# A change to a kernel

A Trainium2 kernel in raw Bass. Each change is traced through the code before it is run; then its result is given, and at the end why.

## The inputs

From the reference program:

~~~python
D_MODEL = 1024
BATCH = 1
SEQ = 256
DEPTH = 2
HEAD_DIM = 64
D_MIX = D_MODEL
SSM_WIDTH = D_MIX // 4
SSM_CH = 16
SSM_GROUPS = SSM_WIDTH // SSM_CH
SSM_STATE = 64
ATTN_HEADS = (D_MIX - SSM_WIDTH) // (2 * HEAD_DIM)
MLA_HEADS = ATTN_HEADS
MLA_NOPE = HEAD_DIM
MLA_ROPE = HEAD_DIM // 2
MLA_V = HEAD_DIM
MLA_Q_RANK = 192
MLA_KV_RANK = 128
NSA_HEADS = ATTN_HEADS
NSA_KV_HEADS = 2
NSA_REP = NSA_HEADS // NSA_KV_HEADS
NSA_DIM = HEAD_DIM
CMP_BLOCK = 32
CMP_STRIDE = 16
SEL_BLOCK = 64
SEL_TOPN = 8
WINDOW = 256
REL_BUCKETS = 32
REL_MAX_DIST = 128
XATTN_HEADS = 4
XATTN_DIM = D_MODEL // XATTN_HEADS
MEM_TOKENS = 256
FF_DENSE = 2816
N_EXPERTS = 8
TOP_K = 2
FF_EXPERT = 3584
Q_BLOCK = 128
ROPE_THETA = 10000.0
EPS = 1e-6
NEG_INF = -1e30
FORCE = 1e9
N_DENSE = (DEPTH + 1) // 2
N_MOE = DEPTH // 2
MLA_WIDTH = MLA_HEADS * MLA_V
NSA_WIDTH = NSA_HEADS * NSA_DIM
IN_COLS = sum(IN_SPLITS)
kernel_name = "hymba_s5_mla_nsa_moe_trunk"
~~~

The reference program's inputs, by name, type and shape:

~~~text
x: float32 [1, 256, 1024]
mem: float32 [1, 256, 1024]
w_in: float32 [2, 1024, 1778]
w_out: float32 [2, 1024, 1024]
mix_norm: float32 [2, 1024]
out_norm: float32 [2, 1024]
ssm_a_re: float32 [2, 16, 64]
ssm_a_im: float32 [2, 16, 64]
ssm_b_re: float32 [2, 16, 64, 16]
ssm_b_im: float32 [2, 16, 64, 16]
ssm_c_re: float32 [2, 16, 16, 64]
ssm_c_im: float32 [2, 16, 16, 64]
ssm_d: float32 [2, 256]
ssm_log_dt: float32 [2, 16]
ssm_w_glu: float32 [2, 256, 256]
mla_q_norm: float32 [2, 192]
mla_w_uq: float32 [2, 192, 576]
mla_kv_norm: float32 [2, 128]
mla_w_ukv: float32 [2, 128, 768]
nsa_cmp_pe: float32 [2, 2, 32, 64]
nsa_cmp_w1: float32 [2, 2, 2048, 64]
nsa_cmp_w2: float32 [2, 2, 64, 64]
rel_bias: float32 [32, 6]
xattn_norm: float32 [2, 1024]
mem_norm: float32 [2, 1024]
xattn_wq: float32 [2, 1024, 1024]
xattn_wkv: float32 [2, 1024, 2048]
xattn_wo: float32 [2, 1024, 1024]
ffn_norm: float32 [2, 1024]
dense_w_gate: float32 [1, 1024, 2816]
dense_w_up: float32 [1, 1024, 2816]
dense_w_down: float32 [1, 2816, 1024]
moe_router: float32 [1, 1024, 8]
moe_w_gate: float32 [1, 8, 1024, 3584]
moe_w_up: float32 [1, 8, 1024, 3584]
moe_w_down: float32 [1, 8, 3584, 1024]
final_norm: float32 [1024]
~~~

## The kernel

This version passes the check below. Parts that the changes do not touch are left out, as marked.

~~~python
import math
from contextlib import ExitStack
import concourse.bass as bass
from concourse import mybir
import numpy as np
ALU = mybir.AluOpType
ACT = mybir.ActivationFunctionType
AX = mybir.AxisListType
F32 = mybir.dt.float32
F32R = mybir.dt.float32r
U32 = mybir.dt.uint32
I32 = mybir.dt.int32
P = 128
D = 1024
KD = D // P
T = 256
TT = T // P
# ... lines 18 to 26 left out
FD, FE = 2816, 3584
NE = 8
PIECE = 256
DENSE_PIECES, MOE_PIECES = FD // PIECE, FE // PIECE
# ... lines 31 to 33 left out
RING = 6
SLOT = 2048
COMMON = 27
DENSE_CHUNKS = 3 * DENSE_PIECES
MOE_CHUNKS = 3 * MOE_PIECES
LAYER_CHUNKS = COMMON + DENSE_CHUNKS
assert LAYER_CHUNKS % RING == 0 and MOE_CHUNKS % RING == 0
CHUNKS = LAYER_CHUNKS + COMMON + NE * MOE_CHUNKS
MOE_FIRST = LAYER_CHUNKS + COMMON
# ... lines 43 to 49 left out
C_MIX, C_OUT, C_XN, C_MEM, C_FFN = 0, 8, 16, 24, 32
# ... lines 51 to 130 left out
NAMES = [j[0] for j in JOBS]
assert len(set(NAMES)) == len(NAMES)
# ... lines 133 to 143 stand in the diff
    def __getitem__(self, name):
        return self.sems[name]
    def at(self, name, n):
        return self.turn * MOE_COUNTS[name] + n
def trunk(nc, x, mem, weights, lparams, consts, onehot, relb, fgain, out, scratch, biasline, routed, expert_out, mem_cols):
    with ExitStack() as ctx:
# ... lines 150 to 153 left out
        def over(name, shape, of, at=0):
            return nc.alloc_sbuf_tensor_at(name, shape, F32R, offset=place[of] + 4 * at)
        def sem(name):
            return ctx.enter_context(nc.semaphore(name))
        ring = sb("ring", [P, RING, SLOT])
        attn = sb("attn", [P, 3 * SLOT])
        h = sb("h", [P, TT, D])
        row = sb("row", [P, TT, D])
# ... lines 162 to 195 left out
        upper = over("upper", [P, 3, SLOT], "attn")
        lower = over("lower", [P, RING, SLOT], "ring")
# ... lines 198 to 210 left out
        flag = sb("flag", [1, 1], I32)
# ... lines 212 to 217 left out
        ident = cs("ident")
# ... lines 219 to 221 left out
        half = cs("half")
# ... lines 223 to 237 left out
        bigf = big[:, :, :, :].rearrange("p a b n -> p (a b n)")
# ... lines 239 to 259 left out
        ss = small[:, 0:8]
        rstd = small[:, 8:16]
# ... lines 262 to 272 left out
        ssh = small[:, 436:440]
# ... lines 274 to 278 left out
        banks = [ctx.enter_context(nc.psum_tensor(f"bank{i}", [P, 512], F32)) for i in range(8)]
        ob = [banks[5], banks[6]]
        yb = banks[7]
        landed = [sem(f"landed{i}") for i in range(RING)]
        weights_used = sem("weights_used")
# ... lines 284 to 287 left out
        cols_landed = sem("cols_landed")
        lp_landed = sem("lp_landed")
# ... lines 290 to 295 stand in the diff
        mem_kept = sem("mem_kept")
        mem_back = sem("mem_back")
# ... lines 298 to 347 left out
        route_pe = sem("route_pe")
        flag_ready = sem("flag_ready")
# ... lines 350 to 356 stand in the diff
        zeroed = sem("zeroed")
        def index(name):
# ... lines 359 to 369 left out
        def wait_tile(eng, l, name):
# ... lines 371 to 373 left out
            else:
                eng.wait_ge(weights_used, l * LAYER_CHUNKS + RING + c + 1)
# ... lines 376 to 380 left out
        def f32(ap):
            return ap.bitcast(F32)
# ... lines 383 to 392 left out
        def layer_chunk_upper(act, l, c):
            act.wait_ge(landed[c % RING], 16 * (LAYER_CHUNKS // RING * l + c // RING + 1))
            if c >= 2:
                before = c - 1 if c == MEM_FIRST else c - 2
                act.wait_ge(weights_used, l * LAYER_CHUNKS + RING + before + 1)
            elif l:
                act.wait_ge(weights_used, RING + LAYER_CHUNKS - 2 + c)
            act.activation(upper_slot(c), ring[:, c % RING, :], ACT.Copy).then_inc(wt_upper[l], 1)
        def layer_chunk_lower(dve, l, c):
            dve.wait_ge(wt_upper[l], c + 1)
            dve.tensor_tensor(lower[:, c % RING, :], ring[:, c % RING, :], f32(upper_slot(c)), ALU.subtract).then_inc(wt_split[l], 1)
        hr = bigf[:, 0:1024].rearrange("p (b t n) -> p b t n", b=2, t=TT)
        gs = bigf[:, 2048:3072].rearrange("p (b t n) -> p b t n", b=2, t=TT)
        def third(q):
            return (q + 2) % 3
        def upper_part(act, land, first, c, turns, used, base, done):
            q = first + c
            act.wait_ge(land[q % RING], 16 * (q // RING + 1 + turns))
            if base is not None:
                act.wait_ge(used, base)
            act.activation(upper[:, third(q), :], ring[:, q % RING, :], ACT.Copy).then_inc(done, 1)
# ... lines 414 to 417 left out
        def dense_pe(pe, last_rows, last_columns):
            f0 = COMMON
            def part(i, half, n):
# ... lines 421 to 445 left out
            def down(i, n, start=False, between=None):
# ... lines 447 to 459 left out
                ins.then_inc(weights_used, 1)
            def step(i, n, start=False, between=None):
                part(i + 1, 0, n + 1)
                turn(i, n)
                part(i + 1, 1, n + 1)
                down(i, n, start, between=between)
# ... lines 466 to 476 left out
            def last_down():
# ... lines 478 to 481 left out
                for nn in range(2):
                    for t in range(TT):
# ... lines 484 to 488 left out
                        ins.then_inc(weights_used if (nn, t) == (1, TT - 1) else dense_done, 1)
            return last_down
        lg = bigf[:, 3072:3088].rearrange("p (t e) -> p t e", t=TT)
        sel = bigf[:, 3088:3104].rearrange("p (t e) -> p t e", t=TT)
        comb = bigf[:, 3104:3120].rearrange("p (t e) -> p t e", t=TT)
        rank = bigf[:, 3120:3136].rearrange("p (t e) -> p t e", t=TT)
# ... lines 495 to 501 left out
        before = cs("before")
        ones = cs("ones")
        def route_on_pe(pe, last_rows, last_columns):
# ... lines 505 to 512 left out
            ins.then_inc(route_pe, 1)
            pe.wait_ge(route, 1)
            pe.matmul(banks[6][:, 0:16], before, sel16, start=True, stop=False, skip_group_check=True)
# ... lines 516 to 521 stand in the diff
        slot8 = bigf[:, 3200:3216].rearrange("p (t e) -> p t e", t=TT)
        over8 = bigf[:, 3216:3232].rearrange("p (t e) -> p t e", t=TT)
        base8 = bigf[:, 3232:3240]
        choice = bigf[:, 3264:3296].rearrange("p (t c e) -> p t c e", t=TT, c=2)
        picked = bigf[:, 3296:3328].rearrange("p (t c e) -> p t c e", t=TT, c=2)
        pos4 = bigf[:, 3328:3332]
        over4 = bigf[:, 3332:3336]
        src4 = bigf[:, 3336:3340]
        oh = xvf[:, 0:256].rearrange("p (t j) -> p t j", t=TT)
# ... lines 531 to 536 stand in the diff
                return upper[:, third(first + c), :], lower[:, (first + c) % RING, :]
            def part(i, half, buf, count):
                up, lo = operands(3 * i - 1 + half, count)
                for k in range(4):
                    w = slice(k * 512, (k + 1) * 512)
                    kk = 4 * half + k
                    ins = split_product(pe, banks[i % 2][:, :], xeu[buf][:, kk, :], xel[buf][:, kk, :], up[:, w], lo[:, w],
                                        half == 0 and k == 0, half == 1 and k == 3)
                ins.then_inc(used, 1)
            def turn(i, g):
# ... lines 547 to 549 left out
                ins.then_inc(m["htr"], 1)
            def down(i, g, start=False, stop=False, final=False, between=None):
                up, lo = operands(3 * i + 2 if final else 3 * i + 4, 3 * g + (3 if final else 5))
                pe.wait_ge(m["ht"], m.at("ht", g + 1))
# ... lines 554 to 561 left out
                ins.then_inc(used, 1)
            def gather_first():
                pe.wait_ge(row_ready[1], 4)
                pe.wait_ge(m["onehot"], m.at("onehot", 1))
                for k in range(KD):
# ... lines 567 to 569 left out
                    if k == KD // 2 - 1:
                        ins.then_inc(m["half"], 1)
                ins.then_inc(m["gathered"], 1)
            def turn_rows(e, buf, loads):
                pe.wait_ge(m[f"rows{buf}"], m.at(f"rows{buf}", 16 * loads))
                pe.wait_ge(m["xe"], m.at("xe", e))
                for k in range(KD):
                    ins = pe.transpose(banks[5 + k // 4][:, (k % 4) * P:(k % 4 + 1) * P], xr[:, buf, k * P:(k + 1) * P], ident)
                ins.then_inc(m["gathered"], 1)
            def turn_onehot():
                pe.wait_ge(m["onehot"], m.at("onehot", 2))
                for t in range(TT):
# ... lines 582 to 594 stand in the diff
                turn(i, g)
                part(i + 1, 1, after, 3 * g + 4)
                if start:
                    pe.wait_ge(m["y"], m.at("y", e + 1))
                down(i, g, start, stop, between=between)
            def expert(e, buf, loads=None):
                step(0, e, 0, buf, buf, start=True)
                step(1, e, 1, buf, buf)
                with pe.Fori(1, N // 2 - 1) as r:
# ... lines 604 to 609 left out
                if loads is not None:
                    step(0, e, N - 2, buf, buf)
                    pe.wait_ge(m["xe"], m.at("xe", e + 2))
# ... lines 613 to 617 left out
            for half in range(2):
                if half == 0:
                    pe.wait_ge(m["xe_half"], m.at("xe_half", 1))
                else:
                    pe.wait_ge(m["xe"], m.at("xe", 1))
                pe.wait_ge(m["split"], m.at("split", half + 1))
                up, lo = upper[:, third(first + half), :], lower[:, (first + half) % RING, :]
                for k in range(4):
                    w = slice(k * 512, (k + 1) * 512)
                    kk = 4 * half + k
                    ins = split_product(pe, banks[0][:, :], xeu[0][:, kk, :], xel[0][:, kk, :], up[:, w], lo[:, w],
                                        half == 0 and k == 0, half == 1 and k == 3)
                ins.then_inc(used, 1)
            with pe.Fori(0, NE // 2 - 1) as pair:
                expert(2 * pair, 0, pair + 1)
                expert(2 * pair + 1, 1, pair + 1)
# ... lines 634 to 640 stand in the diff
                if first and c == 0:
                    wait_tile(act, 0, "xp3")
                upper_part(act, landed, COMMON, c, r, weights_used,
                           (None if c == 0 else RING + COMMON) if first else RING + COMMON + c - 2 + 6 * r, upper_done)
            def silu(i, n):
                if isinstance(n, int) and n == 0:
                    act.wait_ge(rstd_ready[0], 5)
                for t in range(TT):
                    if t == 0:
                        act.wait_ge(gu_done, n + 1)
                    else:
                        act.wait_ge(weights_used, RING + COMMON + (2 if isinstance(n, int) and n == 0 else 3 * n + 1))
                    if not (isinstance(n, int) and n == 0):
                        act.wait_ge(hid_done, TT * (n - 1) + t + 1)
                    act.activation(gs[:, i % 2, t, :], banks[5 + t][:, 0:256], ACT.Silu,
                                   scale=rstd[:, t:t + 1]).then_inc(silu_done, 1)
            def copy_units(i, n):
                act.wait_ge(hT_tr, n + 1)
                if not (isinstance(n, int) and n < 2):
                    act.wait_ge(weights_used, RING + COMMON + 3 * n - 1)
                act.activation(htu[:, i % 2, :], banks[7][:, :], ACT.Copy).then_inc(units_upper, 1)
            def step(i, n, r=0, chunks=3):
                copy_units(i, n)
                up(3 * i + 5, r)
                silu(i + 1, n + 1)
                for c in range(1, chunks):
                    up(3 * i + 5 + c, r)
# ... lines 668 to 678 left out
            with act.Fori(1, e) as r:
# ... lines 680 to 683 left out
            next_trigonometry()
            step(1, 2 * e + 1, e)
# ... lines 686 to 692 stand in the diff
                           (None if c == 0 else base) if isinstance(e, int) and isinstance(r, int) and e == 0 and c < 3 else free,
                           m["upper"])
            def silu(i, g):
                act.wait_ge(used, base + (2 if isinstance(g, int) and g == 0 else 3 * g + 1))
                act.activation(gs[:, i % 2, 0, :], banks[i % 2][:, 0:256], ACT.Silu).then_inc(m["silu"], 1)
            def copy_units(i, g):
                act.wait_ge(m["htr"], m.at("htr", g + 1))
                act.activation(htu[:, i % 2, 0:256], banks[2][:, 0:256], ACT.Copy).then_inc(m["ht_up"], 1)
            def copy_onehot():
                act.wait_ge(m["oh_t"], m.at("oh_t", 1))
                act.activation(ohT, banks[7][:, 0:256], ACT.Copy).then_inc(m["oh"], 1)
            def gathered(e, buf):
                first_rows = isinstance(e, int) and e == 0
                if first_rows:
                    act.wait_ge(m["half"], m.at("half", 1))
                for k in range(KD):
                    if k == (KD // 2 if first_rows else 0):
                        act.wait_ge(m["gathered"], m.at("gathered", e + 1))
                    act.activation(xeu[buf][:, k, :], banks[5 + k // 4][:, (k % 4) * P:(k % 4 + 1) * P], ACT.Copy,
                                   scale=cols[:, C_FFN + k:C_FFN + k + 1]).then_inc(m["xe_up"], 1)
# ... lines 713 to 721 stand in the diff
                copy_units(i, g)
                up(c, e, r)
                silu(i + 1, g + 1)
                for j in range(1, chunks):
                    up(c + j, e, r)
            def expert(e, buf, more=True):
                step(0, e, 0)
                step(1, e, 1)
                with act.Fori(1, N // 2 - 1) as r:
                    step(0, e, 2 * r, r)
                    step(1, e, 2 * r + 1, r)
                if more:
                    gathered(e + 1, 1 - buf)
                    step(0, e, N - 2, c=3 * (N - 2) + 5)
                    step(1, e, N - 1, c=3 * (N - 1) + 5)
                    expert_rows(e, MOE_CHUNKS * e + 3 * N + 2)
                else:
# ... lines 739 to 744 stand in the diff
                wait_tile(act, 1, "xp3")
            else:
                act.wait_ge(used, base)
            up(0, 0)
            up(1, 0)
            features()
# ... lines 751 to 760 left out
        def dense_dve(dve, last_half, next_angles):
            def low(c, n=0):
                lower_part(dve, COMMON, c, upper_done, c + 1 + n, split_done)
            def product(i, n):
                for t in range(TT):
                    dve.wait_ge(silu_done, TT * n + t + 1)
                    if t == 0 and not (isinstance(n, int) and n < 2):
                        dve.wait_ge(hT_tr, n - 1)
                    dve.scalar_tensor_tensor(hr[:, i % 2, t, :], banks[5 + t][:, 256:512], rstd[:, t:t + 1], gs[:, i % 2, t, :],
                                             ALU.mult, ALU.mult).then_inc(hid_done, 1)
            def units(i, n):
                dve.wait_ge(units_upper, n + 1)
                dve.tensor_tensor(htl[:, i % 2, :], banks[7][:, :], f32(htu[:, i % 2, :]), ALU.subtract).then_inc(hT_done, 1)
            def step(i, n, r=0, chunks=3):
                units(i, n)
                low(3 * i + 5, 6 * r)
                product(i + 1, n + 1)
                for c in range(1, chunks):
                    low(3 * i + 5 + c, 6 * r)
# ... lines 780 to 798 left out
            for n in range(2):
                for t in range(TT):
                    if (n, t) == (1, TT - 1):
                        dve.wait_ge(weights_used, RING + LAYER_CHUNKS)
                    else:
                        dve.wait_ge(dense_done, 2 * n + t + 1)
                    hs = h[:, t, n * 512:(n + 1) * 512]
                    dve.tensor_tensor(hs, hs, banks[2 * t + n][:, :], ALU.add).then_inc(ffn_added, 1)
        def router_on_dve(dve):
            n = [0]
            def link(ins):
                n[0] += 1
                ins.then_inc(ar1, 1)
                dve.wait_ge(ar1, n[0])
# ... lines 813 to 816 left out
            def choose():
# ... lines 818 to 829 left out
                dve.tensor_tensor(sel, comb, oh1, ALU.add).then_inc(route, 1)
                dve.wait_ge(route_pe, 2)
                link(dve.tensor_copy(rank, banks[6][:, 0:16].rearrange("p (t e) -> p t e", t=TT)))
            def differences():
                dve.wait_ge(rstd_ready[1], 5)
                link(dve.tensor_tensor(wd[:, 0:2], top[:, :, 1], top[:, :, 0], ALU.subtract))
                dve.tensor_tensor(wd[:, 0:2], wd[:, 0:2], rstd[:, 0:2], ALU.mult).then_inc(route, 1)
# ... lines 837 to 839 left out
                dve.tensor_scalar(flag[0:1, 0:1], eight[0:1, 10:11], float(P) + 0.5, None, ALU.is_gt).then_inc(flag_ready, 1)
            def shares():
                dve.wait_ge(flag_ready, 1)
# ... lines 843 to 850 left out
        def moe_dve(dve, m, tile, first, choose, differences, shares):
            places = cs("iota")[:, tile * P:(tile + 1) * P]
# ... lines 853 to 856 left out
            def gathered(e, buf):
                for k in range(KD):
# ... lines 859 to 862 left out
                    if k == KD // 2 - 1 and isinstance(e, int) and e == 0:
                        ins.then_inc(m["xe_half"], 1)
                ins.then_inc(m["xe"], 1)
            def low(c, e, n=0):
                lower_part(dve, first, c, m["upper"], m.at("upper", MOE_CHUNKS * e + c + 1 + n), m["split"])
            def product(i, g):
                dve.wait_ge(m["silu"], m.at("silu", g + 1))
                dve.tensor_tensor(hr[:, i % 2, 0, :], gs[:, i % 2, 0, :], banks[i % 2][:, 256:512], ALU.mult).then_inc(m["hid"], 1)
            def units(i, g):
                dve.wait_ge(m["ht_up"], m.at("ht_up", g + 1))
                dve.tensor_tensor(htl[:, i % 2, 0:256], banks[2][:, 0:256], f32(htu[:, i % 2, 0:256]),
                                  ALU.subtract).then_inc(m["ht"], 1)
            def step(i, e, n, r=0, c=None, chunks=3):
                c = 3 * i + 5 if c is None else c
                g = N * e + n
                units(i, g)
                low(c, e, 6 * r)
                product(i + 1, g + 1)
# ... lines 881 to 892 stand in the diff
                with dve.Fori(1, N // 2 - 1) as r:
                    step(0, e, 2 * r, r)
                    step(1, e, 2 * r + 1, r)
                gathered(e + 1, 1 - buf)
                step(0, e, N - 2, c=3 * (N - 2) + 5)
                step(1, e, N - 1, c=3 * (N - 1) + 5)
# ... lines 899 to 921 stand in the diff
            differences()
            low(1, 0)
# ... lines 924 to 927 left out
            product(0, 0)
            low(4, 0)
            with dve.Fori(0, NE // 2 - 1) as pair:
                expert(2 * pair, 0)
# ... lines 932 to 939 stand in the diff
            def link(ins):
                n[0] += 1
                ins.then_inc(m["index"], 1)
                pool.wait_ge(m["index"], m.at("index", n[0]))
            def load(e):
                pool.dma_start(xr[:, e % 2, :], routed[e * P:(e + 1) * P, :]).then_inc(m[f"rows{e % 2}"], 16)
            pool.sem_inc(m["ye_free"], 1)
# ... lines 947 to 966 left out
            link(pool.tensor_scalar(src4, pos4, float((NE - 1) * P), None, ALU.min))
            link(pool.tensor_copy(from_slot[:, :], src4))
            assert n[0] == INDEX_STEPS
            for t in range(TT):
                for c in range(2):
                    j = 2 * t + c
                    pool.indirect_dma_start(routed[:, :], bass.IndirectOffsetOnAxis(ap=to_slot[:, j:j + 1], axis=0),
                                            row[:, t, :], None).then_inc(m["sent"], 16)
            pool.wait_ge(m["sent"], m.at("sent", 64))
# ... lines 976 to 983 stand in the diff
                if e + 3 < NE:
                    load(e + 3)
                pool.wait_ge(m["y"], m.at("y", e + 2))
                pool.dma_start(expert_out[e * P:(e + 1) * P, :], ye).then_inc(m["stored"], 16)
                pool.wait_ge(m["stored"], m.at("stored", 16 * (e + 1)))
                pool.sem_inc(m["ye_free"], 1)
            for j in range(4):
                pool.indirect_dma_start(fetched[:, j, :], None, expert_out[:, :],
                                        bass.IndirectOffsetOnAxis(ap=from_slot[:, j:j + 1], axis=0)).then_inc(m["fetched"], 16)
        block = ctx.enter_context(nc.Block())
        @block.sync
        def _(sp):
            sp.dma_start(ident, consts[:, 0:P]).then_inc(cst_landed, 16)
            sp.dma_start(h[:, :, :], x.rearrange("(t p) n -> p t n", p=P)).then_inc(x_landed, 16)
            ncols = LP["cols"][1]
            def load(q, chunk):
                sp.wait_ge(weights_used, q + 1)
                sp.dma_start(ring[:, q % RING, :], weights[chunk]).then_inc(landed[q % RING], 16)
            def load_round(r, first, chunk):
                for s in range(RING):
                    sp.wait_ge(weights_used, r * RING + (first + s + 1))
                    sp.dma_start(ring[:, (first + s) % RING, :], weights[chunk + r * RING + s]).then_inc(landed[(first + s) % RING], 16)
            for s in range(RING):
                load(s, s)
                if s == 0:
                    sp.wait_ge(cst_landed, 16)
                    sp.dma_start(cst[:, P:], consts[:, P:]).then_inc(cst_landed, 16)
                if s == 1:
                    sp.dma_start(memrows, mem.rearrange("(t p) n -> p t n", p=P)).then_inc(mem_landed, 16)
            sp.wait_ge(p_dve, 2)
            sp.dma_start(biasline[:, :], biasrow).then_inc(s_scr, 16)
            load(RING, RING)
            sp.dma_start(lp[:, ncols:], lparams[0][:, ncols:]).then_inc(lp_landed, 16)
            for q in range(RING + 1, 2 * RING):
                load(q, q)
            with sp.Fori(2, CHUNKS // RING) as r:
# ... lines 1020 to 1035 stand in the diff
            def finish(name, ins):
                ins.then_inc(mm_done[l] if JOBS[index(name)][2] is None else weights_used, 1)
            def turn_blocks(stage, src, tiles, t):
# ... lines 1039 to 1110 left out
            for l in range(L):
# ... lines 1112 to 1394 left out
                    last_down = dense_pe(pe, last_rows, last_columns)
                else:
# ... lines 1397 to 1405 stand in the diff
        @block.scalar
        def _(act):
            A = act.activation
            seq = [0]
            def link(ins):
                seq[0] += 1
                ins.then_inc(act_seq, 1)
                act.wait_ge(act_seq, seq[0])
            def drained(ins):
                ins.then_inc(act_drained[l], 1)
            def transposes_upper(l, stage, gain, tiles=range(4), to=colr):
                for i in tiles:
                    wait_tile(act, l, f"{stage}T{i}")
                    for k in range(2):
                        kk = 2 * i + k
                        ins = A(to[:, kk, :], bank(f"{stage}T{i}")[:, k * T:(k + 1) * T], ACT.Copy,
                                scale=cols[:, gain + kk:gain + kk + 1])
# ... lines 1423 to 1430 left out
            def memory_scale():
                act.wait_ge(p_pool, 1)
                for t in range(TT):
                    A(memrows[:, t, :], memrows[:, t, :], ACT.Copy, scale=rstd[:, 6 + t:7 + t]).then_inc(p_act, 1)
            def memory_drain(i):
                act.wait_ge(p_pe, 1 + (2 if i == 0 else 4))
                A(memraw[:, 2 * i:2 * i + 2, :], banks[5 + i % 3][:, :], ACT.Copy).then_inc(p_act, 1)
            act.dma_start(lp[:, 0:LP["cols"][1]], lparams[0][:, 0:LP["cols"][1]]).then_inc(cols_landed, 16)
            act.dma_start(pt[0:33, 0, :], onehot).then_inc(bias_landed, 16)
# ... lines 1440 to 1445 stand in the diff
                ins.then_inc(squared[l], 1)
            for l in range(L):
                xh = columns[l]
                if l:
                    act.wait_ge(hid_done, TT * DENSE_PIECES)
                    act.wait_ge(ftab_ready[l], 1)
                    A(bigf[:, 2048:4096], rowf, ACT.Copy).then_inc(ftab_ready[l], 1)
# ... lines 1453 to 1493 left out
                A(z[:, 1, 192:320], z[:, 1, 192:320], ACT.Copy, scale=rstd[:, 5:6]).then_inc(z_ready[l], 1)
# ... lines 1495 to 1499 left out
                for k in range(KD):
                    A(xh[:, k, :], memraw[:, k, :], ACT.Copy, scale=cols[:, C_MEM + k:C_MEM + k + 1]).then_inc(mem_upper[l], 1)
# ... lines 1502 to 1533 left out
                def exponentials(i):
# ... lines 1535 to 1538 left out
                    A(p[:, 128:384], p[:, 128:384], ACT.Exp, bias=mx[:, a + 1:a + 2], scale=-1.0,
                      accum_out=sums[:, a + 1:a + 2]).then_inc(prob_ready[l], 1)
# ... lines 1541 to 1593 left out
                for i in range(XH):
                    wait_tile(act, l, f"xq{i}")
                    drained(A(xq[:, 2 * i:2 * i + 2, :], bank(f"xq{i}")[:, :], ACT.Copy))
# ... lines 1597 to 1602 left out
                for i in range(XH):
                    wait_tile(act, l, f"xo{i}")
                    A(xor[:, 2 * i:2 * i + 2, :], bank(f"xo{i}")[:, :], ACT.Copy).then_inc(tr_upper[l], 1)
# ... lines 1606 to 1614 left out
                def rows_and_weights():
                    act.wait_ge(rstd_ready[l], 5)
                    for t in range(TT):
                        A(row[:, t, :], h[:, t, :], ACT.Copy, scale=rstd[:, t:t + 1]).then_inc(row_ready[l], 1)
                    act.wait_ge(route, 2)
                    A(wd[:, 0:2], wd[:, 0:2], ACT.Exp).then_inc(route, 1)
                if l == 0:
                    dense_act(act, first_features, last_features, next_steps, lambda: trigonometry(1))
# ... lines 1623 to 1638 stand in the diff
            def link(ins):
                seq[0] += 1
                ins.then_inc(dve_seq, 1)
                dve.wait_ge(dve_seq, seq[0])
# ... lines 1643 to 1646 left out
            def tt(out, a, b, op):
                return dve.tensor_tensor(out, a, b, op)
            def squares(src, junk, to):
                return dve.tensor_tensor_reduce(junk, src, src, 1.0, 0.0, ALU.mult, ALU.add, to)
            def mean_eps(a, n, width):
                return dve.tensor_scalar(ss[:, a:a + n], ss[:, a:a + n], 1.0 / width, EPS, ALU.mult, ALU.add)
# ... lines 1653 to 1667 left out
            def angles(l):
# ... lines 1669 to 1683 left out
                dve.tensor_scalar(ab, ab, 1.0, math.pi / 2, ALU.mult, ALU.add).then_inc(par_ready[l], 1)
# ... lines 1685 to 1704 left out
            for l in range(L):
# ... lines 1706 to 1941 left out
                def add_half(stage, n, t):
                    wait_tile(dve, l, f"{stage}{n}_{t}")
                    hs = h[:, t, n * 512:(n + 1) * 512]
                    drained(tt(hs, hs, bank(f"{stage}{n}_{t}")[:, :], ALU.add))
                def half_squares(stage, n, t):
                    settled(f"{stage}{n}_{t}")
                    hs = h[:, t, n * 512:(n + 1) * 512]
# ... lines 1949 to 2039 left out
                    choose()
                if l == 0:
# ... lines 2042 to 2061 stand in the diff
            def link(ins):
                seq[0] += 1
                ins.then_inc(pool_seq, 1)
                pool.wait_ge(pool_seq, seq[0])
            def tt(out, a, b, op):
                return pool.tensor_tensor(out, a, b, op)
            def power(a, n, counter):
                tt(rstd[:, a:a + n], ss[:, a:a + n], half[:, 0:1].broadcast_to([P, n]), ALU.pow).then_inc(counter, 1)
# ... lines 2070 to 2087 left out
            for l in range(L):
# ... lines 2089 to 2111 left out
                for j in range(8):
# ... lines 2113 to 2119 left out
                    pool.sem_inc(state_ready[l], 1)
# ... lines 2121 to 2126 left out
                if l == 0:
# ... lines 2128 to 2134 left out
                    pool.dma_start(routed[0:NE * P, :].rearrange("(e p) n -> p e n", p=P),
                                   gz.unsqueeze(1).broadcast_to([P, NE, D])).then_inc(zeroed, 16)
                    pool.dma_start(expert_out[(NE - 1) * P:(NE - 1) * P + 1, :], gz[0:1, :]).then_inc(zeroed, 16)
                    pool.wait_ge(zeroed, 32)
                    pool.wait_ge(next_lp_landed, 16)
                    tables(1, *(f.rearrange("p (j n) -> p j n", j=8) for f in (colf, rowf)), bigf[:, 3072:4096])
                    for m in (1, 2, 4, 8, 16, 32, 64):
                        link(double(m))
                    double(128).then_inc(ftab_ready[1], 1)
# ... lines 2144 to 2158 stand in the diff
        at, w = CS[name]
        c[:a.shape[0], at:at + w] = a
    p = np.arange(P)
    put("ident", np.eye(P, dtype=np.float32))
# ... lines 2163 to 2213 left out
        for now, after in zip(flat, flat[1:]):
# ... lines 2215 to 2255 left out
        at, w = LP[name]
# ... lines 2257 to 2261 left out
    for at, name in ((C_MIX, "mix_norm"), (C_OUT, "out_norm"), (C_XN, "xattn_norm"), (C_MEM, "mem_norm"), (C_FFN, "ffn_norm"),
                     (C_ARE, "ssm_a_re"), (C_AIM, "ssm_a_im"), (C_D, "ssm_d"), (C_KVN, "mla_kv_norm")):
# ... lines 2264 to 2298 left out
    at, w = CS["router"]
# ... lines 2300 to 2317 left out
~~~

## The check

Each version is built for the chip and then run in the instruction-level simulator with its race detector on. The run must end, and the outputs must be finite and agree with the reference within bounds. A version can fail by a data race, a semaphore race, a deadlock, NaN or inf, wrong values, a read of memory that it has not written, or a refusal by the build. The simulator fills memory that was never written with NaN and refuses most reads of bytes that still belong to an earlier tile. The race detector takes semaphore waits and drains, with what follows from them, as order. Queue order serves between TensorE's matmuls and transposes, except in the row-tile case below; on another engine it does not order a compute instruction's write after an earlier compute instruction's read, whatever the distance. It also counts as data races, when nothing orders them, two engines on one PSUM bank and 32-partition quadrant, reads included; two matmuls from different row tiles of one tiling mode into one bank and quadrant; and two Pool instructions in which different Q7 cores both read or both write the same 16 partitions, the cores being counted from each operand's start partition. A wait on an engine's compute instruction covers its earlier compute instructions. Most reads of SBUF or PSUM bytes last written under another tensor's name are refused, padding included.

## Change 1, to the kernel above

~~~diff
--- before.py
+++ after.py
@@ -133,11 +133,12 @@
 DRAINS = {e: [j[0] for j in JOBS if j[1] == e] for e in ("act", "dve")}
 PLAIN = [j[0] for j in JOBS if j[2] is None]
 INDEX_STEPS = 18
+SUM_ORDER = (0, 2, 1, 3)
 MOE_COUNTS = {"onehot": 2, "gathered": NE, "xe": NE, "oh_t": 1, "oh": 1, "silu": NE * MOE_PIECES, "hid": NE * MOE_PIECES,
-              "htr": NE * MOE_PIECES, "ht": NE * MOE_PIECES, "ht_up": NE * MOE_PIECES, "y": NE + 1, "scat": 4, "added": 4,
+              "htr": NE * MOE_PIECES, "ht": NE * MOE_PIECES, "ht_up": NE * MOE_PIECES, "y": NE + 1, "scat": 4,
               "upper": NE * MOE_CHUNKS, "split": NE * MOE_CHUNKS, "xe_up": NE * KD, "index": INDEX_STEPS, "sent": 64,
               "rows0": 16 * (NE // 2 - 1), "rows1": 16 * (NE // 2), "stored": 16 * (NE - 1), "ye_free": NE, "fetched": 64,
-              "merged": 4, "half": 1, "xe_half": 1}
+              "merged": 8, "half": 1, "xe_half": 1, "y_half": 1}
 class ExpertPass:
     def __init__(self, sems, turn):
         self.sems, self.turn = sems, turn
@@ -290,6 +291,8 @@
         next_lp_landed = sem("next_lp_landed")
         s_scr = sem("s_scr")
         s_out = sem("s_out")
+        scaled_first = sem("scaled_first")
+        scaled_second = sem("scaled_second")
         bias_spread = sem("bias_spread")
         bias_back = sem("bias_back")
         rows_read = sem("rows_read")
@@ -350,7 +353,6 @@
         moe_sems = {n: sem(f"moe_{n}") for n in MOE_COUNTS}
         moe = [ExpertPass(moe_sems, i) for i in range(2)]
         flag_again = sem("flag_again")
-        final_ready = sem("final_ready")
         p_dve, p_act, p_pool, p_pe = sem("p_dve"), sem("p_act"), sem("p_pool"), sem("p_pe")
         f_dve, f_act, f_pool = sem("f_dve"), sem("f_act"), sem("f_pool")
         fg_landed = sem("fg_landed")
@@ -516,6 +518,7 @@
             pe.matmul(banks[6][:, 8:16], ones, sel[:, 0, :], start=False, stop=True, skip_group_check=True).then_inc(route_pe, 1)
             pe.matmul(banks[7][:, 16:24], ones, sel[:, 0, :], start=True, stop=False)
             pe.matmul(banks[7][:, 16:24], ones, sel[:, 1, :], start=False, stop=True).then_inc(route_pe, 1)
+        out_rows = out.rearrange("(t p) n -> p t n", p=P)
         xr = memraw[:, :, :].rearrange("p (b k) n -> p b (k n)", b=2)
         fetched = lp[:, 128:128 + 4 * D].rearrange("p (j n) -> p j n", j=4)
         fg = lp[:, 128 + 4 * D:128 + 5 * D]
@@ -531,6 +534,7 @@
         ohT = xvf[:, 256:512]
         ye = xkf[:, 1024:2048]
         N = MOE_PIECES
+        sums_in = [banks[i] for i in (5, 6, 7, 2)]
         def moe_pe(pe, m, used, first):
             def operands(c, count):
                 pe.wait_ge(m["split"], m.at("split", count))
@@ -582,13 +586,18 @@
                     ins = pe.transpose(banks[7][:, t * P:(t + 1) * P], oh[:, t, :], ident)
                 ins.then_inc(m["oh_t"], 1)
             def scatter_last():
-                pe.wait_ge(m["y"], m.at("y", NE + 1))
+                pe.wait_ge(m["merged"], m.at("merged", 8))
                 pe.wait_ge(m["oh"], m.at("oh", 1))
-                for t in range(TT):
-                    for nn in range(2):
-                        q = 2 * t + nn
-                        pe.matmul(banks[(5, 6, 7, 2)[q]][:, :], ohT[:, t * P:(t + 1) * P], ye[:, nn * 512:(nn + 1) * 512],
-                                  start=True, stop=True).then_inc(m["scat"], 1)
+                for q in SUM_ORDER:
+                    pe.matmul(sums_in[q][:, :], ident, h[:, q // 2, (q % 2) * 512:(q % 2 + 1) * 512], start=True, stop=False)
+                for n, q in enumerate(SUM_ORDER):
+                    t, nn = q // 2, q % 2
+                    if n == 0:
+                        pe.wait_ge(m["y_half"], m.at("y_half", 1))
+                    if n == TT:
+                        pe.wait_ge(m["y"], m.at("y", NE + 1))
+                    pe.matmul(sums_in[q][:, :], ohT[:, t * P:(t + 1) * P], ye[:, nn * 512:(nn + 1) * 512],
+                              start=False, stop=True).then_inc(m["scat"], 1)
             def step(i, e, n, buf, after, start=False, stop=False, between=None):
                 g = N * e + n
                 part(i + 1, 0, after, 3 * g + 3)
@@ -634,7 +643,6 @@
             expert(NE - 2, 0, NE // 2)
             expert(NE - 1, 1)
             scatter_last()
-            pe.wait_ge(m["added"], m.at("added", 4))
         def dense_act(act, first_features, last_features, next_steps, next_trigonometry):
             def up(c, r=0):
                 first = c < 3 and isinstance(r, int)
@@ -686,7 +694,7 @@
             step(DENSE_PIECES - 3, DENSE_PIECES - 3)
             step(DENSE_PIECES - 2, DENSE_PIECES - 2, chunks=1)
             copy_units(DENSE_PIECES - 1, DENSE_PIECES - 1)
-        def moe_act(act, m, used, base, land, first, features):
+        def moe_act(act, m, used, base, land, first, features, before_rows):
             def up(c, e, r=0):
                 free = base + MOE_CHUNKS * e + c - 2 + 6 * r
                 upper_part(act, land, first, c, e * (MOE_CHUNKS // RING) + r, used,
@@ -713,9 +721,10 @@
             def expert_rows(e, chunks):
                 act.wait_ge(used, base + chunks)
                 act.wait_ge(m["ye_free"], m.at("ye_free", e + 1))
-                for nn in range(2):
-                    ins = act.activation(ye[:, nn * 512:(nn + 1) * 512], banks[3 + nn][:, :], ACT.Copy)
-                ins.then_inc(m["y"], 1)
+                first, last = (act.activation(ye[:, nn * 512:(nn + 1) * 512], banks[3 + nn][:, :], ACT.Copy) for nn in range(2))
+                if isinstance(e, int) and e == NE - 1:
+                    first.then_inc(m["y_half"], 1)
+                last.then_inc(m["y"], 1)
             def step(i, e, n, r=0, c=None, chunks=3):
                 c = 3 * i + 5 if c is None else c
                 g = N * e + n
@@ -739,6 +748,7 @@
                     copy_onehot()
                     step(0, e, N - 2, c=3 * (N - 2) + 5, chunks=1)
                     copy_units(1, N * e + N - 1)
+                    before_rows()
                     expert_rows(e, MOE_CHUNKS * e + MOE_CHUNKS)
             act.sem_inc(m["y"], 1)
             if first == MOE_FIRST:
@@ -881,12 +891,14 @@
                 for j in range(1, chunks):
                     low(c + j, e, 6 * r)
             def merge(j):
-                t, c = j % TT, j // TT
+                c, q = j // 4, j % 4
+                t, s = q // 2, slice((q % 2) * 512, (q % 2 + 1) * 512)
                 dve.wait_ge(m["fetched"], m.at("fetched", 64))
                 if c:
-                    dve.wait_ge(m["merged"], m.at("merged", j - TT + 1))
+                    dve.wait_ge(m["merged"], m.at("merged", q + 1))
                 w = wd[:, 2 + t:3 + t] if c == 0 else wd[:, t:t + 1]
-                dve.scalar_tensor_tensor(h[:, t, :], fetched[:, 2 * t + c, :], w, h[:, t, :], ALU.mult, ALU.add).then_inc(m["merged"], 1)
+                dve.scalar_tensor_tensor(h[:, t, s], fetched[:, 2 * t + c, s], w, h[:, t, s],
+                                         ALU.mult, ALU.add).then_inc(m["merged"], 1)
             def expert(e, buf):
                 step(0, e, 0)
                 step(1, e, 1)
@@ -899,23 +911,25 @@
             def expert_last(e):
                 step(0, e, 0)
                 step(1, e, 1)
-                with dve.Fori(1, N // 2 - 3) as r:
+                with dve.Fori(1, N // 2 - 5) as r:
                     step(0, e, 2 * r, r)
                     step(1, e, 2 * r + 1, r)
-                for n in range(N - 6, N - 2):
+                for n in range(N - 10, N - 2):
                     step(n % 2, e, n, c=3 * n + 5)
-                    merge(n - (N - 6))
-                step(0, e, N - 2, c=3 * (N - 2) + 5, chunks=1)
+                    merge(n - (N - 10))
+                units(0, N * e + N - 2)
+                last_low(3 * N - 1, e, 0)
+                product(1, N * e + N - 1)
+                last_low(3 * N - 1, e, 1)
                 units(1, N * e + N - 1)
-            def add_last():
-                dve.wait_ge(m["merged"], m.at("merged", 4))
-                for t in range(TT):
-                    for nn in range(2):
-                        q = 2 * t + nn
-                        dve.wait_ge(m["scat"], m.at("scat", q + 1))
-                        hs = h[:, t, nn * 512:(nn + 1) * 512]
-                        dve.scalar_tensor_tensor(hs, banks[(5, 6, 7, 2)[q]][:, :], comb[:, t, NE - 1:NE], hs,
-                                                 ALU.mult, ALU.add).then_inc(m["added"], 1)
+            def last_low(c, e, part):
+                q = first + c
+                if part == 0:
+                    dve.wait_ge(m["upper"], m.at("upper", MOE_CHUNKS * e + c + 1))
+                s = slice(part * SLOT // 2, (part + 1) * SLOT // 2)
+                ins = dve.tensor_tensor(lower[:, q % RING, s], ring[:, q % RING, s], f32(upper[:, third(q), s]), ALU.subtract)
+                if part == 1:
+                    ins.then_inc(m["split"], 1)
             low(0, 0)
             choose()
             onehot_first()
@@ -932,8 +946,6 @@
                 expert(2 * pair + 1, 1)
             expert(NE - 2, 0)
             expert_last(NE - 1)
-            add_last()
-            dve.wait_ge(m["added"], m.at("added", 4))
         def moe_pool(pool, m, tile):
             places = cs("iota")[:, tile * P:(tile + 1) * P]
             n = [0]
@@ -976,8 +988,9 @@
             load(1)
             load(2)
             pool.wait_ge(m["gathered"], m.at("gathered", 1))
+            pool.wait_ge(m["xe"], m.at("xe", 1))
             for t in range(TT):
-                ins = pool.tensor_scalar(oh[:, t, :], places, rank[:, t, NE - 1:NE], sel[:, t, NE - 1:NE], ALU.is_equal, ALU.mult)
+                ins = pool.tensor_scalar(oh[:, t, :], places, rank[:, t, NE - 1:NE], comb[:, t, NE - 1:NE], ALU.is_equal, ALU.mult)
             ins.then_inc(m["onehot"], 1)
             for e in range(NE - 1):
                 pool.wait_ge(m["gathered"], m.at("gathered", e + 2))
@@ -1020,16 +1033,17 @@
                 load_round(r, 0, 0)
             for q in range(CHUNKS // RING * RING, CHUNKS):
                 load(q, q)
-            sp.wait_ge(flag_again, 1)
+            sp.wait_ge(flag_ready, 1)
             v = sp.value_load(flag[0:1, 0:1], min_val=0, max_val=1)
             with sp.If(v == 1):
+                sp.wait_ge(flag_again, 1)
                 with sp.Fori(0, NE * MOE_CHUNKS // RING) as r:
                     load_round(r, CHUNKS, MOE_FIRST)
             with sp.Else():
                 sp.nop()
-            sp.wait_ge(final_ready, 2)
-            sp.dma_start(out.rearrange("(t p) n -> p t n", p=P), row[:, :, :]).then_inc(s_out, 16)
-            sp.wait_ge(s_out, 16)
+            sp.wait_ge(scaled_first, 1)
+            sp.dma_start(out_rows[:, 0, :], row[:, 0, :]).then_inc(s_out, 16)
+            sp.wait_ge(s_out, 32)
         @block.tensor
         def _(pe):
             mm = pe.matmul
@@ -1397,9 +1411,10 @@
                     wait_drained(pe, l, "fT1")
                     route_on_pe(pe, last_rows, last_columns)
                     moe_pe(pe, moe[0], weights_used, MOE_FIRST)
-            pe.wait_ge(flag_again, 1)
+            pe.wait_ge(flag_ready, 1)
             v = pe.value_load(flag[0:1, 0:1], min_val=0, max_val=1)
             with pe.If(v == 1):
+                pe.wait_ge(flag_again, 1)
                 moe_pe(pe, moe[1], weights_used, CHUNKS)
             with pe.Else():
                 pe.nop()
@@ -1440,6 +1455,10 @@
             act.dma_start(pt[0:33, 1, 0:NH], relb).then_inc(bias_landed, 16)
             act.wait_ge(cols_landed, 16)
             step_lengths(0)
+            seen = []
+            def read_flag():
+                act.wait_ge(flag_ready, 1)
+                return act.value_load(flag[0:1, 0:1], min_val=0, max_val=1)
             def row_squares():
                 for t in range(TT):
                     ins = A(row[:, t, :], h[:, t, :], ACT.Square, accum_out=ss[:, t:t + 1])
@@ -1623,16 +1642,22 @@
                     layer_chunk_upper(act, 1, 0)
                     layer_chunk_upper(act, 1, 1)
                 else:
-                    moe_act(act, moe[0], weights_used, RING + MOE_FIRST, landed, MOE_FIRST, rows_and_weights)
-            act.wait_ge(flag_again, 1)
-            v = act.value_load(flag[0:1, 0:1], min_val=0, max_val=1)
-            with act.If(v == 1):
-                moe_act(act, moe[1], weights_used, RING + CHUNKS, landed, CHUNKS, lambda: None)
+                    moe_act(act, moe[0], weights_used, RING + MOE_FIRST, landed, MOE_FIRST, rows_and_weights,
+                            lambda: seen.append(read_flag()))
+            def finish(m):
+                for n, q in enumerate(SUM_ORDER):
+                    act.wait_ge(m["scat"], m.at("scat", n + 1))
+                    A(bigf[:, q * 512:(q + 1) * 512], sums_in[q][:, :], ACT.Square, accum_out=ssh[:, q:q + 1]).then_inc(f_act, 1)
+                act.wait_ge(f_pool, 1)
+                A(row[:, 1, :], row[:, 1, :], ACT.Copy, scale=rstd[:, 1:2]).then_inc(scaled_second, 1)
+                act.wait_ge(scaled_second, 1)
+                act.dma_start(out_rows[:, 1, :], row[:, 1, :]).then_inc(s_out, 16)
+            with act.If(seen[0] == 0):
+                finish(moe[0])
             with act.Else():
-                act.nop()
-            act.wait_ge(f_pool, 1)
-            for t in range(TT):
-                A(row[:, t, :], h[:, t, :], ACT.Copy, scale=rstd[:, t:t + 1]).then_inc(f_act, 1)
+                act.wait_ge(flag_again, 1)
+                moe_act(act, moe[1], weights_used, RING + CHUNKS, landed, CHUNKS, lambda: None, lambda: None)
+                finish(moe[1])
         @block.vector
         def _(dve):
             seq = [0]
@@ -2042,20 +2067,28 @@
                     dense_dve(dve, last_half, lambda: angles(1))
                 else:
                     moe_dve(dve, moe[0], 0, MOE_FIRST, last_half_and_choose, differences, shares)
-            dve.sem_inc(flag_again, 1)
+            def finish(m):
+                dve.wait_ge(fg_landed, 16)
+                for n, q in enumerate(SUM_ORDER):
+                    dve.wait_ge(m["scat"], m.at("scat", n + 1))
+                    s = slice((q % 2) * 512, (q % 2 + 1) * 512)
+                    tt(row[:, q // 2, s], sums_in[q][:, :], fg[:, s], ALU.mult)
+                dve.wait_ge(f_act, 4)
+                link(tt(ss[:, 0:2], ssh[:, 0:4:2], ssh[:, 1:4:2], ALU.add))
+                mean_eps(0, 2, D).then_inc(f_dve, 1)
+                dve.wait_ge(f_pool, 1)
+                dve.tensor_scalar(row[:, 0, :], row[:, 0, :], rstd[:, 0:1], None, ALU.mult).then_inc(scaled_first, 1)
+            dve.wait_ge(flag_ready, 1)
             v = dve.value_load(flag[0:1, 0:1], min_val=0, max_val=1)
-            with dve.If(v == 1):
+            with dve.If(v == 0):
+                finish(moe[0])
+            with dve.Else():
+                for n, q in enumerate(SUM_ORDER):
+                    dve.wait_ge(moe[0]["scat"], n + 1)
+                    link(dve.tensor_copy(h[:, q // 2, (q % 2) * 512:(q % 2 + 1) * 512], sums_in[q][:, :]))
+                dve.sem_inc(flag_again, 1)
                 moe_dve(dve, moe[1], 1, CHUNKS, *[lambda: None] * 3)
-            with dve.Else():
-                dve.nop()
-            for t in range(TT):
-                squares(h[:, t, :], bigf[:, t * D:(t + 1) * D], ss[:, t:t + 1]).then_inc(f_dve, 1)
-            dve.wait_ge(f_dve, 2)
-            mean_eps(0, 2, D).then_inc(f_dve, 1)
-            dve.wait_ge(fg_landed, 16)
-            for t in range(TT):
-                dve.wait_ge(f_act, t + 1)
-                tt(row[:, t, :], row[:, t, :], fg, ALU.mult).then_inc(final_ready, 1)
+                finish(moe[1])
         @block.gpsimd
         def _(pool):
             seq = [0]
@@ -2144,15 +2177,18 @@
                 else:
                     pool.dma_start(fg, fgain.broadcast_to([P, D])).then_inc(fg_landed, 16)
                     moe_pool(pool, moe[0], 0)
-            pool.wait_ge(flag_again, 1)
+            def finish():
+                pool.wait_ge(f_dve, 1)
+                power(0, 2, f_pool)
+            pool.wait_ge(fg_landed, 16)
+            pool.wait_ge(flag_ready, 1)
             v = pool.value_load(flag[0:1, 0:1], min_val=0, max_val=1)
-            with pool.If(v == 1):
+            with pool.If(v == 0):
+                finish()
+            with pool.Else():
+                pool.wait_ge(flag_again, 1)
                 moe_pool(pool, moe[1], 1)
-            with pool.Else():
-                pool.nop()
-            pool.wait_ge(f_dve, 3)
-            power(0, 2, f_pool)
-            pool.wait_ge(fg_landed, 16)
+                finish()
 def constants():
     c = np.zeros((P, CSW), np.float32)
     def put(name, a):
~~~

### Trace

1. The diff, in order.
- Constants: `SUM_ORDER`; `MOE_COUNTS` loses `added`, `merged` becomes 8, `y_half` is new.
- Semaphores: `scaled_first` and `scaled_second` in, `final_ready` out.
- Names: `out_rows`; `sums_in` = banks 5, 6, 7, 2.
- `scatter_last`: identity matmuls of `h` open four groups and the scatter matmuls close them; `added` waits go.
- `moe_act`: `before_rows`, and `y_half` on the first `ye` half.
- DVE: `merge` works in 512-column halves, 8 of them; `expert_last` unrolls n = 4..11; `last_low` splits chunk 41; `add_last` goes.
- Pool: the last one-hot takes `comb` instead of `sel` and waits `xe`.
- SP: waits `flag_ready`, stores only `row[:, 0, :]`, waits `s_out` 32.
- All engines: flag read after `flag_ready`; the second pass waits `flag_again`.
- ACT and DVE: new `finish` reading `sums_in`. Pool: `finish` does the power.

2. Merge counts. N = 3584/256 = 14. `Fori(1, N // 2 - 5)` is r = 1, so n = 2, 3; the unrolled loop does 4..11 with `merge(0..7)`. For j = 4, q = 0 and the wait is merged >= 1; for j = 7 it is merged >= 4. Each c = 1 half thus follows its c = 0 half. `fetched[:, 2 * t + c, s]` and the weights match the old choice. The total is 8, as in `MOE_COUNTS`.

3. Does merging at n = 4 deadlock? It waits fetched 64. Pool's last loop trip, e = 6, waits y >= 8, which is the initial `sem_inc` plus seven `expert_rows`. `expert_rows(6)` waits 3N + 2 = 44 chunks, two into expert 7. DVE has issued `low` up to chunk 3·4+5+2 = 19 of expert 7 by then. No cycle.

4. `last_low`. Chunk 41 is split around `product(1, ...)`. That product waits silu 14 of the expert, which needs used 3·13+1 = 40, chunks 0..39. PE's `part(13, 1)` waits split 3·12+4 = 40 and so does not need chunk 41. The final down waits split 3·13+3 = 42, given by part 1's increment. Part 0 waits the `upper` count that covers both halves, and the second half of the ring slot is still untouched when read. In order.

5. `scatter_last` banks. Who last read banks 5, 6, 7, 2? Banks 5 and 6: ACT and DVE in `gathered`, covered by the `xe` waits. Bank 7: `copy_onehot`, covered by `m["oh"]`. Bank 2: `units`, covered by the `ht` wait in `down`. The groups sit in four different banks; `start=True` on the identity product clears each bank's bits and the later `start=False` adds, as the Trainium skill's PSUM page describes. n = 0, 1 are q = 0, 2, both nn = 0, reading the first `ye` half after `y_half`; n = 2 waits y NE + 1. Counts agree. `h` is complete at merged 8.

6. The one-hot with `comb`. The old code multiplied the result by `comb[:, t, NE-1]`; scaling the one-hot row is the same sum if `comb` is zero for unselected tokens. The lines that write the final `comb` in `shares` and place it relative to `gathered(0, 0)` are left out. The new `xe` wait covers DVE's earlier instructions; nothing printed contradicts it.

7. Flag reads. `flag` is written once with `.then_inc(flag_ready, 1)` and every engine waits that count before `value_load`. `flag_again` is waited only inside the overflow branch and incremented there by DVE. Consistent.

8. `link` in DVE's two branches. Is the Python counter valid in both? `finish(moe[0])` in the `If` body raises `seq[0]` from K to K+1. The `Else` body then emits its first link with a wait for K+2, while at run time the skipped `If` leaves `dve_seq` at K+1 after that instruction. If the flag is 1 DVE stops there. With flag 0, the `If` body waits K+1 and gets it. The flag needs more than 128 of 256 tokens on one expert, where the mean is 64, so the ordinary run most likely takes flag 0. This is a fault on an uncommon path.

9. `finish` on the flag-0 path, banks. ACT: `act.wait_ge(m["scat"], m.at("scat", n + 1))`, then Square reads `sums_in[q][:, :]`, incrementing `f_act`. DVE: `dve.wait_ge(m["scat"], m.at("scat", n + 1))`, then `tt(row[:, q // 2, s], sums_in[q][:, :], fg[:, s], ALU.mult)`. What orders the two? For n = 0 both wait scat 1 and both read bank 5 on all 128 partitions. DVE's first wait on ACT is `dve.wait_ge(f_act, 4)`, after all four reads. ACT's first wait on DVE's later work is `f_pool`, after its four Squares. The `fg_landed` wait on DVE concerns a DMA only. For n = 1, bank 7 behaves the same on scat 2; n = 3 on bank 2 likewise. None of the four pairs is ordered.

10. Does a pair of reads count? The Trainium skill's PSUM page says ScalarE read with VectorE read on one bank and quadrant raises the collision, and the check counts reads. Elsewhere this kernel orders such pairs: `product` waits `silu`, `units` waits `ht_up`. Here no such wait exists.

11. Rest of `finish`. ACT writes `bigf` 0:2048, below `comb` at 3104; the `hr` operands there were already consumed. DVE's `row` writes follow the `sent` DMA reads through fetched, merged and scat. `mean_eps` follows the linked add; Pool's power follows `f_dve` 1; both scalings wait `f_pool`. The ACT scaling of `row[:, 1, :]` reads DVE's writes through that chain. SP's and ACT's stores each give 16, and SP waits 32. No further problem.

12. Weighing. The ACT/DVE double read of banks 5, 7, 6, 2 in `finish` is unordered on every schedule of the ordinary path, though values would come out right. The `link` miscount needs an expert overflow. The forecast is a data race reported on a PSUM bank, first bank 5.

Verdict before the run: it fails with a data race (chance of passing: 5 in 100).

### Result

The version failed with a data race.

~~~text
PsumBankConflict: PSUM bank conflict (core 0): Activation READ(bank5) and the earlier DVE READ(bank5) both use PSUM bank 5, partitions 0-31, and nothing orders them: the earlier instruction is DVE instruction #1509 and engine Activation is only synchronized with DVE instructions through #1508.
Prior Instruction I-11374 : DVE TensorTensor wait:S[moe_scat]>=1 out=[dt.float32@row_set:[[2048, 128], [1, 512]]] in=[dt.float32@bank5_set:[[512, 128], [1, 512]], dt.float32@lp_set+4224:[[7269, 128], [1, 512]]] op=AluOpType.mult 
Current Instruction I-8596 : ACT Activation wait:S[moe_scat]>=1 out=[dt.float32@big_set:[[4096, 128], [1, 512]], dt.float32@small_set+436:[[512, 128], [1, 1]]] in=[dt.float32@bank5_set:[[512, 128], [1, 512]], 0, 1, 0] func=ActivationFunctionType.Square  update:S[f_act]++1
~~~

## Trying a fix

Step 9 found it: Activation's Square on `bank5` and DVE's TensorTensor #1509 both wait only for `moe_scat` >= 1; Activation knows DVE through #1508. Each DVE product must await its `f_act` count, which covers all four banks in both passes. Step 8's `link` miscount is mended too.

~~~diff
--- before.py
+++ after.py
@@ -2072,8 +2072,9 @@
                 for n, q in enumerate(SUM_ORDER):
                     dve.wait_ge(m["scat"], m.at("scat", n + 1))
+                    dve.wait_ge(f_act, n + 1)
                     s = slice((q % 2) * 512, (q % 2 + 1) * 512)
                     tt(row[:, q // 2, s], sums_in[q][:, :], fg[:, s], ALU.mult)
-                dve.wait_ge(f_act, 4)
-                link(tt(ss[:, 0:2], ssh[:, 0:4:2], ssh[:, 1:4:2], ALU.add))
+                tt(ss[:, 0:2], ssh[:, 0:4:2], ssh[:, 1:4:2], ALU.add).then_inc(f_dve, 1)
+                dve.wait_ge(f_dve, 1)
                 mean_eps(0, 2, D).then_inc(f_dve, 1)
                 dve.wait_ge(f_pool, 1)
@@ -2179,5 +2180,5 @@
                     moe_pool(pool, moe[0], 0)
             def finish():
-                pool.wait_ge(f_dve, 1)
+                pool.wait_ge(f_dve, 2)
                 power(0, 2, f_pool)
             pool.wait_ge(fg_landed, 16)
~~~

`f_act` n + 1 puts DVE's read of each bank after ACT's, and ACT waits for no `finish` work of DVE before its four Squares, so no cycle arises. The last wait is already 4. `f_dve` now counts the sum and the mean, so Pool waits for 2, and the untaken branch no longer shifts `dve_seq`. The main risk left is a hidden fault around `comb`, whose writing lines are left out. Chance of passing: 74 in 100.

The patched version passed the check.

The run confirms both readers' new order; it does not show that the overflow branch ran, so the `link` mend is unproven, and the patched version was not run on a chip. The patch cures the conflict and gives up overlap of a DVE product with the Square on its bank. "Must await" is too strong: the reverse order would serve. `dve_seq` never shifted in the untaken branch; Python's `seq[0]` did.

## Why change 1 failed

The deciding rule is that two engines on one PSUM bank and quadrant need an order between them, reads included. The check states it, and the PSUM page of the Trainium skill agrees. Before the change DVE alone read the finished sums in these banks, in `add_last`, and its squares came from `h`. A chip would be harmed too: that page measures ScalarE and VectorE reads colliding, with error status and mostly wrong data.

The trace in hindsight. The forecast was right, and step 9 decided it. Step 12's remark that values would come out right does not hold for a chip, where colliding reads mostly return wrong data.

Step 8's second fault follows from the printed code, though no message shows it. The patched version removes it by taking `link` out of `finish`: the sum and the mean count on `f_dve`, and Pool waits for 2. Nothing printed shows the overflow path being run in either version. Step 8's view that the flag is 0 was a likelihood, though the reported ACT wait for `moe_scat` at 1 fits the first pass. Step 6 rests on the left-out lines of `shares`; the pass speaks for it without showing those lines.

To carry over. When a change makes a second engine read a PSUM bank, check that waits, direct or through other engines, order the two readers wherever they share a 32-partition quadrant. A shared wait on the producing matmul does not order them, and two reads at the same time collide.
